# A change to a kernel

A Trainium2 kernel in Tile. Each change is traced through the code before it is run; then its result is given, and at the end why.

## The inputs

From the reference program:

~~~python
D_MODEL = 1024
BATCH = 1
SEQ = 1024
DEPTH = 1
HEAD_DIM = 64
DIL_GROUPS = ((128, 1), (512, 4), (2048, 16))
N_DIL_GROUPS = 3
A_HEADS_PER_GROUP = 4
A_HEADS = N_DIL_GROUPS * A_HEADS_PER_GROUP
A_WIDTH = A_HEADS * HEAD_DIM
A_OUT = A_HEADS_PER_GROUP * HEAD_DIM
SB_HEADS = 8
SB_WIDTH = SB_HEADS * HEAD_DIM
BLOCK = 128
ROPE_THETA = 10000.0
MEM_LEN = 256
X_HEADS = 4
X_HEAD_DIM = 128
X_WIDTH = X_HEADS * X_HEAD_DIM
D_FF = ((8 * D_MODEL // 3 + 127) // 128) * 128
CONV_WIDTH = 3
EPS = 1e-6
IN_COLS = 3 * A_WIDTH + 3 * SB_WIDTH + 2 * D_MODEL
kernel_name = "hybrid_dilated_stickbreak_gated_block"
_drawn_inputs = setup_inputs
def setup_inputs(seed: int = 0) -> dict:
    key = jax.random.key(seed)
    ks = jax.random.split(key, 20)
    f32 = jnp.float32
    def w(k, shape, fan_in):
        return jax.random.normal(k, shape, f32) * (fan_in ** -0.5)
    def gain(k, shape):
        return 1.0 + 0.02 * jax.random.normal(k, shape, f32)
    L = DEPTH
    return {
        "x": jax.random.normal(ks[0], (BATCH, SEQ, D_MODEL), f32),
        "mem": jax.random.normal(ks[1], (BATCH, MEM_LEN, D_MODEL), f32),
        "ln_mix_g": gain(ks[2], (L, D_MODEL)),
        "w_in": w(ks[3], (L, D_MODEL, IN_COLS), D_MODEL),
        "b_gate": 0.02 * jax.random.normal(ks[4], (L, 2 * D_MODEL), f32),
        "w_branch_a": w(ks[5], (L, A_OUT, D_MODEL), A_OUT),
        "w_branch_b": w(ks[6], (L, SB_WIDTH, D_MODEL), SB_WIDTH),
        "w_out": w(ks[7], (L, D_MODEL, D_MODEL), D_MODEL),
        "ln_x_g": gain(ks[8], (L, D_MODEL)),
        "ln_mem_g": gain(ks[9], (L, D_MODEL)),
        "w_xq": w(ks[10], (L, D_MODEL, X_WIDTH), D_MODEL),
        "w_xkv": w(ks[11], (L, D_MODEL, 2 * X_WIDTH), D_MODEL),
        "w_xo": w(ks[12], (L, X_WIDTH, D_MODEL), X_WIDTH),
        "ln_ffn_g": gain(ks[13], (L, D_MODEL)),
        "w_up": w(ks[14], (L, D_MODEL, 2 * D_FF), D_MODEL),
        "conv_w": w(ks[15], (L, CONV_WIDTH, 2 * D_FF), CONV_WIDTH),
        "conv_b": 0.02 * jax.random.normal(ks[16], (L, 2 * D_FF), f32),
        "w_down": w(ks[17], (L, D_FF, D_MODEL), D_FF),
        "ln_f_g": gain(ks[18], (D_MODEL,)),
    }
def setup_inputs(seed=0):
    import zlib
    import numpy as np
    out = dict(_drawn_inputs(seed))
    spreads = {}
    factors = {'ln_mix_g': 5.767,
     'b_gate': 8.0,
     'ln_x_g': 8.0,
     'ln_mem_g': 8.0,
     'ln_ffn_g': 3.783,
     'conv_b': 3.973,
     'ln_f_g': 2.902}
    for name, (base, spread) in spreads.items():
        noise = np.random.default_rng([zlib.crc32(name.encode()), seed]).standard_normal(out[name].shape)
        drawn = base * np.exp(spread * noise) if base else spread * noise
        out[name] = __import__('jax').numpy.asarray(drawn.astype(out[name].dtype))
    for name, factor in factors.items():
        out[name] = (out[name] * factor).astype(out[name].dtype)
    return out
~~~

## The kernel

This version passes the check below. Parts that the changes do not touch are left out, as marked.

~~~python
from contextlib import ExitStack
import concourse.bass as bass
import concourse.tile as tile
from concourse import mybir
from concourse._compat import with_exitstack
F32 = mybir.dt.float32
F32R = mybir.dt.float32r
AF = mybir.ActivationFunctionType
ALU = mybir.AluOpType
PSUM = bass.MemoryType.PSUM
DRAM = bass.MemoryType.DRAM
P = 128
T = 1024
D = 1024
NK = D // P
HT = 512
MEM = 256
EPS = 1e-6
NEG = -1.0e30
DIL = (1, 4, 16)
NA = 6
NS = 4
# ... lines 23 to 47 stand in the diff
        raw = bp.tile([P, n], F32, tag="wr", name="wr", bufs=3)
        nc.sync.dma_start(raw, dram)
        return raw
    def split(raw):
        n = raw.shape[1]
        hi = bp.tile([P, n], F32R, tag="wh", name="wh", bufs=4)
        lo = bp.tile([P, n], F32R, tag="wl", name="wl", bufs=4)
# ... lines 55 to 62 stand in the diff
        hi = bp.tile([P, NK, HT], F32R, tag="a2h", name="a2h", bufs=2)
        lo = bp.tile([P, NK, HT], F32R, tag="a2l", name="a2l", bufs=2)
        return hi, lo
    def mm3(ps, wl, rl, first, last):
        (wh, wo), (rh, ro) = wl, rl
        nc.tensor.matmul(ps, wh, rh, start=first, stop=False)
        nc.tensor.matmul(ps, wh, ro, start=False, stop=False)
        nc.tensor.matmul(ps, wo, rh, start=False, stop=last)
    def hilo(hi, lo, ps, scale=None):
        if scale is None:
            nc.scalar.activation(hi, ps, AF.Copy)
            nc.vector.tensor_tensor(lo, ps, f(hi), op=ALU.subtract)
# ... lines 75 to 87 stand in the diff
            tp = pp.tile([P, 512], F32, tag="tr", name="trg", bufs=2)
            for i, xn in enumerate(xns):
# ... lines 90 to 100 stand in the diff
    cst = ap.tile([P, 512], F32, name="cst")
# ... lines 102 to 149 stand in the diff
            for h in range(2):
                for kk in range(4):
# ... lines 152 to 165 stand in the diff
            if dil == 1:
                nc.scalar.activation(xs[:, h * HT:(h + 1) * HT], ps[h], AF.Copy)
            else:
                nc.scalar.activation(xs.rearrange("p (r l) -> p r l", r=dil)[:, :, h * n:(h + 1) * n],
# ... lines 170 to 201 stand in the diff
        if g not in tab:
            c = ap.tile([P, T], F32, tag="cos", name="cos")
# ... lines 204 to 209 stand in the diff
        for b in range(4):
            o = (b ^ 1) * 32
            nc.gpsimd.dma_start(xw[b * 32:(b + 1) * 32], xs[o:o + 32])
        nc.vector.tensor_tensor(xs, xs, c, op=ALU.mult)
        nc.gpsimd.tensor_tensor(xw, xw, s, op=ALU.mult)
        nc.vector.tensor_tensor(xs, xs, xw, op=ALU.add)
        return xs
    pairs = {}
    def proj_pair(p):
        st = pairs[p] = {}
        dil = DIL[p // 2] if p < NA else 1
        jq, jk, jv = (p, 6 + p, 12 + p) if p < NA else (18 + p - NA, 22 + p - NA, 26 + p - NA)
        def do_q():
            xs = evac_perm(jq, dil)
            if p < NA:
# ... lines 225 to 259 stand in the diff
        nc.vector.tensor_scalar(nm, ost[:, 128:130], -0.125, None, op0=ALU.mult)
# ... lines 261 to 290 stand in the diff
            t = t4 * 4 + q
            c = ap.tile([P, 3, 2, OW], F32, tag="kg", name="cmb", bufs=4)
            nc.gpsimd.dma_start(c.rearrange("p a b c -> p (a b c)"), o_d[t * P:(t + 1) * P, :])
            m = c[:, :, :, 128:130]
            l = c[:, :, :, 130:132]
            w = ap.tile([P, 8, 2, 2], F32, tag="cw", name="cw", bufs=2)
# ... lines 297 to 300 left out
            for g in range(3):
                nc.vector.tensor_tensor(e[:, g], m[:, g], mx, op=ALU.subtract)
            nc.scalar.activation(e.rearrange("p a b c -> p (a b c)"), e.rearrange("p a b c -> p (a b c)"), AF.Exp,
                                 scale=0.125)
            el = w[:, 4:7]
            for g in range(3):
                nc.vector.tensor_tensor(el[:, g], e[:, g], l[:, g], op=ALU.mult)
# ... lines 308 to 314 stand in the diff
                dst = y if g == 0 else ys
                for b in range(2):
                    nc.vector.tensor_tensor(dst[:, b], c[:, g, b, 0:128].rearrange("p (h d) -> p h d", h=2),
                                            e[:, g, b].unsqueeze(2).to_broadcast([P, 2, 64]), op=ALU.mult)
                if g:
                    nc.vector.tensor_tensor(y, y, ys, op=ALU.add)
            for b in range(2):
                nc.tensor.transpose(tps[b][:, q * P:(q + 1) * P], y[:, b].rearrange("p h d -> p (h d)"), ident)
        for b in range(2):
            ye = ap.tile([P, 512], F32, tag="at", name="ye", bufs=4)
            nc.scalar.activation(ye, tps[b], AF.Copy)
            nc.gpsimd.dma_start(yt_d[b, :, t4 * HT:(t4 + 1) * HT], ye)
    av_cur = {}
    def sb_unit(p, i):
        st = pairs[p]
        L = P * (i + 1)
        if i % 4 == 0:
            av_cur[p] = pp.tile([P, 512], F32, tag="av", name="avs", bufs=1)
        av = av_cur[p]
# ... lines 334 to 353 stand in the diff
            at = []
            for b0 in range(0, i + 1, 4):
                nb = min(4, i + 1 - b0)
                tp = pp.tile([P, 512], F32, tag="tr", name="tra", bufs=2)
                for b in range(nb):
                    nc.tensor.transpose(tp[:, b * P:(b + 1) * P], gg[:, (b0 + b) * P:(b0 + b + 1) * P], ident)
                s = ap.tile([P, 512], F32, tag="at", name="at", bufs=4)
# ... lines 361 to 363 left out
        for b in range(i + 1):
            for a in range(2):
                nc.tensor.matmul(av[a * 64:(a + 1) * 64, (i % 4) * P:(i % 4 + 1) * P],
                                 st["v"][:, b, a * 64:(a + 1) * 64], ats[a][b // 4][:, (b % 4) * P:(b % 4 + 1) * P],
                                 start=b == 0, stop=b == i)
        if i % 4 == 3:
            ye = ap.tile([P, 512], F32, tag="at", name="ye", bufs=4)
            nc.vector.tensor_copy(ye, av)
# ... lines 372 to 382 stand in the diff
            gemms.append((gate, (gates.pop(0),)))
        nu, ngm = len(units), len(gemms)
        if p == NA + NS - 1:
            ngm = TAIL_MIX
        k = 0
        for u, (fn, a) in enumerate(units):
# ... lines 389 to 395 left out
    def quad(name):
        return [pp.tile([P, HT], F32, tag="mm", name=name, bufs=3) for _ in range(3)] + [
            pp.tile([P, HT], F32, tag="av", name=name, bufs=1)]
    def tok_gemm(th, ch, nkg, wdram, lhs, done):
        ps = quad("mmt")
        for kg in range(nkg):
            ws = list(wchunks(wdram[ch, kg]))
            lh = [lhs(2 * kg + kk) for kk in range(2)]
            for t in range(4):
                ts_ = slice(t * P, (t + 1) * P)
                for kk in range(2):
                    lhi, llo = lh[kk]
# ... lines 408 to 430 stand in the diff
    merged = [act2(), act2()]
    for m in range(NK):
        gs = []
# ... lines 434 to 440 stand in the diff
            ws += [(wh[:, c:c + P], wl[:, c:c + P]) for c in range(0, wh.shape[1], P)]
        for th in range(2):
            hs = slice(th * HT, (th + 1) * HT)
            pa = pp.tile([P, HT], F32, tag="mm", name="pa", bufs=3)
            pbr = pp.tile([P, HT], F32, tag="mm", name="pbr", bufs=3)
            for j in range(6):
                yh, yl = yT[j]
# ... lines 448 to 450 left out
            nc.vector.tensor_tensor(gb, pbr, gb, op=ALU.mult)
            nc.vector.tensor_tensor(ga, ga, gb, op=ALU.add)
            hilo(merged[th][0][:, m], merged[th][1][:, m], ga)
    sa.close()
    hpool = ctx.enter_context(tc.tile_pool(name="hpool", bufs=1))
    h = []
    for t in range(8):
# ... lines 458 to 466 stand in the diff
            tok_gemm(th, ch, 4, w_out, lambda k: (hi[:, k], lo[:, k]), residual)
    def feat_gemm(ps, dram, n2):
        for k0, wh, wl in wchunks(dram):
# ... lines 470 to 512 stand in the diff
            for mt in range(2):
                vs = slice(hd * P, (hd + 1) * P)
                mm3(av, (VM[0][:, mt, vs], VM[1][:, mt, vs]), pl[mt], mt == 0, mt == 1)
            o.append(pair_tile("o"))
            hilo(*o[hd], av)
        for hp in range(2):
            for t in range(4):
                soft(hp, t)
            for e in range(2):
                read(hp, e)
        return o
# ... lines 524 to 556 stand in the diff
                    nc.gpsimd.tensor_copy(u[:, 0:2], carry[:, j])
                nc.scalar.activation(u[:, 2:], ps, AF.Copy)
                cw = V_CW + 3 * j
                nc.scalar.activation(y, ps, AF.Identity, scale=vec[:, cw + 2:cw + 3], bias=vec[:, V_CB + j:V_CB + j + 1])
                if th == 0:
                    nc.gpsimd.tensor_copy(carry[:, j], u[:, HT:HT + 2])
                nc.vector.scalar_tensor_tensor(y, u[:, 1:HT + 1], vec[:, cw + 1:cw + 2], y, op0=ALU.mult, op1=ALU.add)
# ... lines 564 to 591 stand in the diff
    inv = (1.0 / (np.float32(10000.0) ** (np.arange(half, dtype=np.float32) * np.float32(2.0 / 64)))).astype(np.float32)
    ang = np.arange(T, dtype=np.float32)[:, None] * inv[None, :]
    cos, sin = np.cos(ang).astype(np.float32), np.sin(ang).astype(np.float32)
    c = np.concatenate([cos, cos, cos, cos], 1).T
    s = np.concatenate([-sin, sin, -sin, sin], 1).T
    tabs = np.stack([np.stack([a.reshape(P, T // d, d).transpose(0, 2, 1).reshape(P, T) for a in (c, s)]) for d in DIL])
# ... lines 598 to 600 left out
    band = np.where((dist >= 0) & (dist <= P), 0.0, NEG)
    k = np.arange(P)[None, :]
    bd = np.where((a >= k) & (a // 64 == k // 64), 0.0, NEG)
    st = np.where(k < a, 0.0, NEG)
    consts = np.concatenate([np.eye(P), band, bd, st], 1).astype(np.float32)
    return np.ascontiguousarray(tabs.astype(np.float32)), np.ascontiguousarray(consts)
def _lay_out(i):
# ... lines 608 to 613 left out
    def tok(w):
        k, n = w.shape
        return c(w.reshape(k // 256, 2, P, n // HT, HT).transpose(3, 0, 2, 1, 4).reshape(n // HT, k // 256, P, 1024))
    def col(v):
        return v.reshape(-1, P).T
    w_in = feat(a["w_in"][0])
    w_br = c(np.concatenate([feat(a["w_branch_a"][0]), feat(a["w_branch_b"][0])], 2))
    cw = a["conv_w"][0].reshape(3, 2 * NF, P).transpose(2, 1, 0).reshape(P, -1)
    vecs = c(np.concatenate([col(a["ln_mix_g"][0]), col(a["ln_x_g"][0]), col(a["ln_mem_g"][0]), col(a["ln_ffn_g"][0]),
                             col(a["b_gate"][0]), col(a["conv_b"][0]), cw], 1))
# ... lines 624 to 630 stand in the diff
    }
def _program(arrays):
    import concourse.bacc as _bacc
    import concourse.tile as _tile
    from concourse import mybir as _mybir
    nc = _bacc.Bacc("TRN2", target_bir_lowering=False, num_devices=1)
    args = [nc.dram_tensor(f"in_{n}_dram", a.shape, _mybir.dt.from_np(a.dtype), kind="ExternalInput").ap()
            for n, a in arrays.items()]
    args.append(nc.dram_tensor("out_0_dram", (T, D), F32, kind="ExternalOutput").ap())
    with _tile.TileContext(nc, schedule_with_timeline_sim=True) as tc:
# ... lines 641 to 648 left out
~~~

## The check

Each version is built for the chip and then run in the instruction-level simulator with its race detector on. The run must end, and the outputs must be finite and agree with the reference within bounds. A version can fail by a data race, a semaphore race, a deadlock, NaN or inf, wrong values, a read of memory that it has not written, or a refusal by the build. The simulator fills memory that was never written with NaN and refuses most reads of bytes that still belong to an earlier tile. Tile gives a tile its slot at its first write; tiles of one tag take their slots in the order in which the code first writes them, while other ready work may be reordered; a deadlock over slots is found when the kernel is built.

## Change 1, to the kernel above

~~~diff
--- before.py
+++ after.py
@@ -23,25 +23,26 @@
 DFF = 2816
 NF = DFF // P
 OW = 132
-GATES = (0, 0, 0, 0, 0, 0, 1, 1, 1)
+NST = 11
+NOST = 5
+GATES = (0, 0, 0, 0, 0, 0, 0, 1, 1)
 TAIL_MIX = 4
 V_MIX, V_X, V_MEM, V_FFN, V_BG, V_CB, V_CW, V_N = 0, 8, 16, 24, 32, 48, 92, 224
 @with_exitstack
-def hybrid_layer(ctx: ExitStack, tc: tile.TileContext, x, mem, w_in, w_br, w_out, w_xq, w_xk, w_xv, w_xo, w_up,
+def hybrid_layer(ctx: ExitStack, tc: tile.TileContext, x, xT, mem, memT, w_in, w_br, w_out, w_xq, w_xk, w_xv, w_xo, w_up,
                  w_down, vecs, ln_f, consts, tabs, out):
     nc = tc.nc
     cp = ctx.enter_context(tc.tile_pool(name="cp", bufs=1))
     dp = ctx.enter_context(tc.tile_pool(name="dp", bufs=1, space=DRAM))
     bp = ctx.enter_context(tc.tile_pool(name="bp", bufs=1))
     pp = ctx.enter_context(tc.tile_pool(name="pp", bufs=1, space=PSUM))
-    skv = ExitStack()
-    kvp = skv.enter_context(tc.tile_pool(name="kvp", bufs=1, side="right"))
     ident = cp.tile([P, P], F32, name="ident")
     vec = cp.tile([P, V_N], F32, name="vec")
-    neghalf = cp.tile([P, 1], F32, name="neghalf")
+    neghalf = cp.tile([P, 8], F32, name="neghalf")
     ga_d = dp.tile([16, P, T], F32, name="ga_d")
     yt_d = dp.tile([6, P, T], F32, name="yt_d")
     o_d = dp.tile([T, NA * OW], F32, name="o_d")
+    rs_d = dp.tile([T], F32, name="rs_d")
     def f(ap):
         return ap.bitcast(F32)
     def raw_w(dram, n=1024):
@@ -55,8 +56,8 @@
         nc.scalar.activation(hi, raw, AF.Copy)
         nc.vector.tensor_tensor(lo, raw, f(hi), op=ALU.subtract)
         return hi, lo
-    def wchunks(dram, n=1024):
-        raw = raw_w(dram, n)
+    def wchunks(dram, n=1024, raw=None):
+        raw = raw_w(dram, n) if raw is None else raw
         for c in range(0, n, 512):
             yield (c // P, ) + split(raw[:, c:min(n, c + 512)])
     def act2():
@@ -75,13 +76,8 @@
         else:
             nc.scalar.activation(hi, ps, AF.Copy, scale=scale)
             nc.vector.scalar_tensor_tensor(lo, ps, scale, f(hi), op0=ALU.mult, op1=ALU.subtract)
-    def rstd_of(xt, junk):
-        ss = bp.tile([P, 1], F32, tag="ss", name="ss", bufs=4)
-        nc.scalar.activation(junk, xt, AF.Square, accum_out=ss)
-        nc.vector.tensor_scalar(ss, ss, 1.0 / D, EPS, op0=ALU.mult, op1=ALU.add)
-        rs = bp.tile([P, 1], F32, tag="rs", name="rs", bufs=4)
-        nc.gpsimd.tensor_tensor(rs, ss, neghalf, op=ALU.pow)
-        return rs
+    def rstd(ss, n=1):
+        nc.gpsimd.tensor_tensor(ss, ss, neghalf[:, :n], op=ALU.pow)
     def transpose_gain(xns, dst, gain):
         n = len(xns)
         for k in range(NK):
@@ -90,11 +86,11 @@
                 nc.tensor.transpose(tp[:, i * P:(i + 1) * P], xn[:, k * P:(k + 1) * P], ident)
             hi, lo = dst(k)
             hilo(hi, lo, tp[:, :n * P], vec[:, gain + k:gain + k + 1])
-    def normed(xt, junk, dst=None):
-        rs = rstd_of(xt, junk)
-        dst = xt if dst is None else dst
-        nc.vector.tensor_scalar(dst, xt, rs, None, op0=ALU.mult)
-        return dst
+    def row_bcast(cols, n):
+        tp = pp.tile([P, 512], F32, tag="tr", name="trr", bufs=2)
+        for i in range(n):
+            nc.tensor.transpose(tp[:, i * P:(i + 1) * P], cols[:, i:i + 1].to_broadcast([P, P]), ident)
+        return tp
     sa = ExitStack()
     ap = sa.enter_context(tc.tile_pool(name="ap", bufs=1, side="right"))
     nc.vector.memset(neghalf, -0.5)
@@ -102,48 +98,42 @@
     band = cst[:, 0:256]
     bdiag = cst[:, 256:384]
     strict = cst[:, 384:512]
-    KT = (kvp.tile([P, 4, MEM], F32R, name="kth"), kvp.tile([P, 4, MEM], F32R, name="ktl"))
-    VM = (kvp.tile([P, 2, HT], F32R, name="vmh"), kvp.tile([P, 2, HT], F32R, name="vml"))
     nT = [act2(), act2()]
-    def junk():
-        return ap.tile([P, D], F32, tag="kg", name="junk", bufs=4)
-    mts = []
-    for t in range(2):
-        mt = ap.tile([P, D], F32, tag="kg", name="mt", bufs=4)
-        nc.sync.dma_start(mt, mem[t * P:(t + 1) * P, :])
-        mts.append(mt)
+    J0 = (0, 6, 12)
+    nc.sync.dma_start(vec, vecs)
+    raw0 = [raw_w(w_in[J0[0]])]
+    ws0 = []
+    for k in range(NK):
+        xt = ap.tile([P, T], F32, tag="xs", name="xt", bufs=4)
+        nc.sync.dma_start(xt, xT[k])
+        if k < 2:
+            raw0.append(raw_w(w_in[J0[k + 1]]))
+        for h in range(2):
+            hilo(nT[h][0][:, k], nT[h][1][:, k], xt[:, h * HT:(h + 1) * HT], vec[:, V_MIX + k:V_MIX + k + 1])
     nc.sync.dma_start(ident, consts[:, 0:P])
-    nc.sync.dma_start(vec, vecs)
-    xts = []
+    nc.sync.dma_start(cst, consts[:, P:])
+    rs8 = ap.tile([P, 8], F32, name="rs8")
     for t in range(8):
-        xt = ap.tile([P, D], F32, tag="st", name="xt", bufs=9)
-        nc.sync.dma_start(xt, x[t * P:(t + 1) * P, :])
-        xts.append(xt)
-    nc.sync.dma_start(cst, consts[:, P:])
-    mT = [ap.tile([P, 4, MEM], F32R, tag="xs", name="mT", bufs=4) for _ in range(4)]
-    transpose_gain([normed(mt, junk()) for mt in mts], lambda k: (mT[k // 4][:, k % 4], mT[2 + k // 4][:, k % 4]), V_MEM)
-    def mem_k():
-        for j in range(4):
-            ps = pp.tile([P, MEM], F32, tag="mm", name="pk", bufs=3)
-            for k0, wh, wl in wchunks(w_xk[j]):
-                for kk in range(4):
-                    k, ks = k0 + kk, slice(kk * P, (kk + 1) * P)
-                    mm3(ps, (wh[:, ks], wl[:, ks]), (mT[k // 4][:, k % 4], mT[2 + k // 4][:, k % 4]), k == 0, k == NK - 1)
-            hilo(KT[0][:, j], KT[1][:, j], ps)
-    def mem_v():
-        ps = [pp.tile([P, HT], F32, tag="mm", name="pv", bufs=3) for _ in range(2)]
-        for kg in range(4):
-            for k0, wh, wl in wchunks(w_xv[kg]):
-                k = 2 * kg + k0 // 4
-                for t in range(2):
-                    ts_ = slice(t * P, (t + 1) * P)
-                    mm3(ps[t], (mT[k // 4][:, k % 4, ts_], mT[2 + k // 4][:, k % 4, ts_]), (wh, wl), k == 0, k == NK - 1)
-        for t in range(2):
-            hilo(VM[0][:, t], VM[1][:, t], ps[t])
-    for th in range(2):
-        xns = [normed(xt, junk()) for xt in xts[4 * th:4 * th + 4]]
-        transpose_gain(xns, lambda k: (nT[th][0][:, k], nT[th][1][:, k]), V_MIX)
-        (mem_v if th else mem_k)()
+        xk = ap.tile([P, D], F32, tag="kg", name="xk", bufs=4)
+        nc.sync.dma_start(xk, x[t * P:(t + 1) * P, :])
+        nc.scalar.activation(xk, xk, AF.Square, accum_out=rs8[:, t:t + 1])
+    nc.vector.tensor_scalar(rs8, rs8, 1.0 / D, EPS, op0=ALU.mult, op1=ALU.add)
+    rstd(rs8, 8)
+    rbc = ap.tile([P, T], F32, name="rbc")
+    for q in range(2):
+        nc.vector.tensor_copy(rbc[:, q * HT:(q + 1) * HT], row_bcast(rs8[:, 4 * q:4 * q + 4], 4))
+    zsc = ap.tile([P, 2, 8], F32, name="zsc")
+    nc.vector.tensor_scalar(zsc[:, 0], rs8, 0.125, None, op0=ALU.mult)
+    nc.vector.tensor_scalar(zsc[:, 1], rs8, -0.125, None, op0=ALU.mult)
+    nc.gpsimd.dma_start(rs_d.rearrange("(t p) -> p t", p=P), rs8)
+    rs_perm = {1: rs8}
+    def load_rs_perm():
+        rs_perm[4] = ap.tile([P, 8], F32, name="rs_p1")
+        rs_perm[16] = ap.tile([P, 8], F32, name="rs_p2")
+        for r in range(4):
+            nc.sync.dma_start(rs_perm[4][:, 2 * r:2 * r + 2], rs_d.rearrange("(c p r) -> r p c", c=2, r=4)[r])
+        for e in range(2):
+            nc.sync.dma_start(rs_perm[16][e * 64:(e + 1) * 64], rs_d.rearrange("(l b e) -> e l b", b=8, e=2)[e])
     def project(j):
         ps = [pp.tile([P, HT], F32, tag="mm", name="mm", bufs=3) for _ in range(2)]
         for k0, wh, wl in wchunks(w_in[j]):
@@ -152,14 +142,32 @@
                     k, ks = k0 + kk, slice(kk * P, (kk + 1) * P)
                     mm3(ps[h], (wh[:, ks], wl[:, ks]), (nT[h][0][:, k], nT[h][1][:, k]), k == 0, k == NK - 1)
         return ps
+    def project_first():
+        bank = lambda tag, bufs: pp.tile([P, HT], F32, tag=tag, name="mm0", bufs=bufs)
+        ps = [[bank("mm", 3), bank("mm", 3)], [bank("mm", 3), bank("av", 1)], [bank("zz", 2), bank("zz", 2)]]
+        for c in range(2):
+            ws = [split(raw0[j][:, c * 512:(c + 1) * 512]) for j in range(3)]
+            for kk in range(4):
+                k, ks = 4 * c + kk, slice(kk * P, (kk + 1) * P)
+                for j in range(3):
+                    for h in range(2):
+                        mm3(ps[j][h], (ws[j][0][:, ks], ws[j][1][:, ks]), (nT[h][0][:, k], nT[h][1][:, k]), k == 0,
+                            k == NK - 1)
+        return dict(zip(J0, ps))
+    ready = project_first()
+    def projected(j):
+        return ready.pop(j) if j in ready else project(j)
+    def evac_rstd(j):
+        ps = projected(j)
+        xs = ap.tile([P, T], F32, tag="xs", name="xr", bufs=4)
+        for h in range(2):
+            hs = slice(h * HT, (h + 1) * HT)
+            nc.vector.tensor_tensor(xs[:, hs], ps[h], rbc[:, hs], op=ALU.mult)
+        return xs
     def gate(j):
-        ps = project(30 + j)
-        g = ap.tile([P, T], F32, tag="xs", name="gpre", bufs=4)
-        for h in range(2):
-            nc.scalar.activation(g[:, h * HT:(h + 1) * HT], ps[h], AF.Identity, bias=vec[:, V_BG + j:V_BG + j + 1])
-        nc.gpsimd.dma_start(ga_d[j], g)
+        nc.gpsimd.dma_start(ga_d[j], evac_rstd(30 + j))
     def evac_perm(j, dil):
-        ps = project(j)
+        ps = projected(j)
         xs = ap.tile([P, T], F32, tag="xs", name="xs", bufs=4)
         n = HT // dil
         for h in range(2):
@@ -170,32 +178,37 @@
                                      ps[h].rearrange("p (l r) -> p r l", r=dil), AF.Copy)
         return xs
     def q_stacks(src):
-        qa = ap.tile([P, T], F32R, tag="st", name="qa", bufs=9)
-        qb = ap.tile([P, T], F32R, tag="st", name="qb", bufs=9)
+        qa = ap.tile([P, T], F32R, tag="st", name="qa", bufs=NST)
+        qb = ap.tile([P, T], F32R, tag="st", name="qb", bufs=NST)
         nc.scalar.activation(qa[0:64], src[0:64], AF.Copy)
         nc.scalar.activation(qb[64:128], src[64:128], AF.Copy)
         nc.vector.tensor_tensor(qa[64:128], src[0:64], f(qa[0:64]), op=ALU.subtract)
         nc.vector.tensor_tensor(qb[0:64], src[64:128], f(qb[64:128]), op=ALU.subtract)
         return qa, qb
     def k_stacks(src):
-        res = []
-        for lo, hi in ((0, 64), (64, 128)):
-            kh = ap.tile([P, T], F32R, tag="st", name="kh", bufs=9)
-            kl = ap.tile([P, T], F32R, tag="st", name="kl", bufs=9)
-            a, b = slice(lo, hi), slice(64 - lo, 128 - lo)
-            nc.scalar.activation(kh[a], src[a], AF.Copy)
-            nc.vector.tensor_tensor(kl[a], src[a], f(kh[a]), op=ALU.subtract)
-            nc.gpsimd.dma_start(kh[b], kh[a])
-            nc.gpsimd.dma_start(kl[b], kl[a])
-            res.append((kh, kl))
-        return res
-    def v_tokens(xs):
+        kl = ap.tile([P, T], F32R, tag="st", name="kl", bufs=NST)
+        kh = []
+        for r in (0, 64):
+            t = ap.tile([P, T], F32R, tag="st", name="kh", bufs=NST)
+            a, b = slice(r, r + 64), slice(64 - r, 128 - r)
+            nc.scalar.activation(t[a], src[a], AF.Copy)
+            nc.vector.tensor_tensor(kl[a], src[a], f(t[a]), op=ALU.subtract)
+            nc.gpsimd.dma_start(t[b], t[a])
+            kh.append((t, kl, a))
+        return kh
+    def qk(z, q, k, i, c0, n):
+        ql = q[:, i * P:(i + 1) * P]
+        kh, kl, rows = k
+        nc.tensor.matmul(z, ql, kh[:, c0:c0 + n], start=True, stop=False)
+        nc.tensor.matmul(z, ql[rows], kl[rows, c0:c0 + n], start=False, stop=True)
+    def v_tokens(xs, rs):
         v = ap.tile([P, 8, P], F32, tag="v", name="v", bufs=2)
         for q in range(2):
             tp = pp.tile([P, 512], F32, tag="tr", name="trv", bufs=2)
             for i in range(4):
                 nc.tensor.transpose(tp[:, i * P:(i + 1) * P], xs[:, (4 * q + i) * P:(4 * q + i + 1) * P], ident)
-            nc.vector.tensor_copy(v[:, 4 * q:4 * q + 4, :].rearrange("p a b -> p (a b)"), tp)
+            nc.vector.tensor_tensor(v[:, 4 * q:4 * q + 4, :], tp.rearrange("p (a b) -> p a b", a=4),
+                                    rs[:, 4 * q:4 * q + 4].unsqueeze(2).to_broadcast([P, 4, P]), op=ALU.mult)
         return v
     tab = {}
     def rope(xs, g):
@@ -204,6 +217,10 @@
             s = ap.tile([P, T], F32, tag="sin", name="sin")
             nc.sync.dma_start(c, tabs[g, 0])
             nc.sync.dma_start(s, tabs[g, 1])
+            rp = rbc.rearrange("p (l r) -> p r l", r=DIL[g])
+            for tb in (c, s):
+                tv = tb.rearrange("p (r l) -> p r l", r=DIL[g])
+                nc.vector.tensor_tensor(tv, tv, rp, op=ALU.mult)
             tab[g] = (c, s)
         c, s = tab[g]
         xw = ap.tile([P, T], F32, tag="xs", name="xw", bufs=4)
@@ -225,35 +242,30 @@
                 rope(xs, p // 2)
             st["q"] = q_stacks(xs)
         def do_k():
-            xs = evac_perm(jk, dil)
             if p < NA:
+                xs = evac_perm(jk, dil)
                 rope(xs, p // 2)
+            else:
+                xs = evac_rstd(jk)
             st["k"] = k_stacks(xs)
         def do_v():
-            st["v"] = v_tokens(evac_perm(jv, dil))
+            st["v"] = v_tokens(evac_perm(jv, dil), rs_perm[dil])
         return [do_q, do_k, do_v]
-    def dil_unit(p, i):
-        g = p // 2
-        st = pairs[p]
+    def dil_scores(u):
+        p, i = u["p"], u["i"]
+        g, st = p // 2, pairs[p]
         if g == 2:
             win, c0, n, mask, blocks = (i // 2) * 256, (i % 2) * P, P, bdiag, [i]
+        elif i % (8 if g == 0 else 2) == 0:
+            win, c0, n, mask, blocks = i * P, 0, P, band[:, 128:256], [i]
         else:
-            nb = 8 if g == 0 else 2
-            if i % nb == 0:
-                win, c0, n, mask, blocks = i * P, 0, P, band[:, 128:256], [i]
-            else:
-                win, c0, n, mask, blocks = (i - 1) * P, 0, 256, band, [i - 1, i]
-        nb = len(blocks)
+            win, c0, n, mask, blocks = (i - 1) * P, 0, 256, band, [i - 1, i]
         ps = pp.tile([P, 512], F32, tag="zz", name="zs", bufs=2)
         sp = ap.tile([P, 2, 256], F32, tag="kg", name="sp", bufs=4)
-        ost = ap.tile([P, OW], F32, tag="ost", name="ost", bufs=3)
+        ost = ap.tile([P, OW], F32, tag="ost", name="ost", bufs=NOST)
         nm = ap.tile([P, 2], F32, tag="nm", name="nm", bufs=3)
         for a in range(2):
-            q, (kh, kl) = st["q"][a], st["k"][a]
-            z = ps[:, a * 256:(a + 1) * 256]
-            ql = q[:, i * P:(i + 1) * P]
-            nc.tensor.matmul(z, ql, kh[:, win:win + 256], start=True, stop=False)
-            nc.tensor.matmul(z, ql, kl[:, win:win + 256], start=False, stop=True)
+            qk(ps[:, a * 256:(a + 1) * 256], st["q"][a], st["k"][a], i, win, 256)
         for a in range(2):
             nc.vector.tensor_tensor_reduce(sp[:, a, :n], ps[:, a * 256 + c0:a * 256 + c0 + n], mask, 1.0, NEG * 2,
                                            ALU.add, ALU.max, ost[:, 128 + a:129 + a])
@@ -261,30 +273,46 @@
         for a in range(2):
             nc.scalar.activation(sp[:, a, :n], sp[:, a, :n], AF.Exp, scale=0.125, bias=nm[:, a:a + 1],
                                  accum_out=ost[:, 130 + a:131 + a])
+        u.update(blocks=blocks, sp=sp, ost=ost)
+    def dil_turn(u):
+        nb, sp = len(u["blocks"]), u["sp"]
         tp = pp.tile([P, 512], F32, tag="tr", name="trp", bufs=2)
         for a in range(2):
             for b in range(nb):
                 o = (a * nb + b) * P
                 nc.tensor.transpose(tp[:, o:o + P], sp[:, a, b * P:(b + 1) * P], ident)
-        pt = ap.tile([P, 512], F32, tag="at", name="pt", bufs=4)
+        pt = u["pt"] = ap.tile([P, 512], F32, tag="at", name="pt", bufs=4)
         nc.scalar.activation(pt[:, :2 * nb * P], tp[:, :2 * nb * P], AF.Copy)
+    def dil_read(u):
+        nb, pt, v = len(u["blocks"]), u["pt"], pairs[u["p"]]["v"]
         av = pp.tile([P, 512], F32, tag="av", name="avd", bufs=1)
-        for a in range(2):
-            for b in range(nb):
+        for b in range(nb):
+            for a in range(2):
                 o = (a * nb + b) * P
-                nc.tensor.matmul(av[:, a * 64:(a + 1) * 64], pt[:, o:o + P], st["v"][:, blocks[b], a * 64:(a + 1) * 64],
+                nc.tensor.matmul(av[a * 64:(a + 1) * 64, 0:P], v[:, u["blocks"][b], a * 64:(a + 1) * 64], pt[:, o:o + P],
                                  start=b == 0, stop=b == nb - 1)
-        nc.vector.tensor_copy(ost[:, 0:128], av[:, 0:128])
+        ot = u["ot"] = ap.tile([P, P], F32, tag="ot", name="ot", bufs=2)
+        nc.scalar.activation(ot, av[:, 0:P], AF.Copy)
+    def dil_store(u):
+        p, i, ost = u["p"], u["i"], u["ost"]
+        to = pp.tile([P, 512], F32, tag="tr", name="tro", bufs=2)
+        nc.tensor.transpose(to[:, 0:P], u["ot"], ident)
+        nc.vector.tensor_copy(ost[:, 0:128], to[:, 0:P])
         cols = slice(p * OW, (p + 1) * OW)
-        if g == 0:
+        if p < 2:
             nc.gpsimd.dma_start(o_d[i * P:(i + 1) * P, cols], ost)
-        elif g == 1:
+        elif p < 4:
             r, b = i // 2, i % 2
             nc.gpsimd.dma_start(o_d.rearrange("(l r) c -> r l c", r=4)[r, b * P:(b + 1) * P, cols], ost)
         else:
             for e in range(2):
                 nc.gpsimd.dma_start(o_d.rearrange("(l r) c -> r l c", r=16)[2 * i + e, :, cols],
                                     ost[e * 64:(e + 1) * 64])
+    dil = [dict(p=n // 8, i=n % 8) for n in range(8 * NA)]
+    def dil_step(n):
+        for d, stage in enumerate((dil_scores, dil_turn, dil_read, dil_store)):
+            if 0 <= n - d < len(dil):
+                stage(dil[n - d])
     def combine(t4):
         tps = [pp.tile([P, 512], F32, tag="tr", name="trc", bufs=2) for _ in range(2)]
         for q in range(4):
@@ -308,7 +336,7 @@
             nc.vector.tensor_tensor(el[:, 0], el[:, 0], el[:, 1], op=ALU.add)
             nc.vector.tensor_tensor(el[:, 0], el[:, 0], el[:, 2], op=ALU.add)
             nc.vector.reciprocal(w[:, 7], el[:, 0])
-            y = ap.tile([P, 2, 2, 64], F32, tag="ost", name="ycmb", bufs=3)
+            y = ap.tile([P, 2, 2, 64], F32, tag="ost", name="ycmb", bufs=NOST)
             ys = ap.tile([P, 2, 2, 64], F32, tag="at", name="yscr", bufs=4)
             for g in range(3):
                 nc.vector.tensor_tensor(e[:, g], e[:, g], w[:, 7], op=ALU.mult)
@@ -334,20 +362,17 @@
         pieces = [(0, L)] if L <= 512 else ([(0, 384), (384, 640)] if L == 640 else [(0, 512), (512, L)])
         ats = []
         for a in range(2):
-            q, (kh, kl) = st["q"][a], st["k"][a]
-            ql = q[:, i * P:(i + 1) * P]
             kp = ap.tile([P, T], F32, tag="kg", name="kp", bufs=4)
             gg = ap.tile([P, T], F32, tag="kg", name="gg", bufs=4)
             for c0, c1 in pieces:
                 z = pp.tile([P, 512], F32, tag="zz", name="zz", bufs=2)
                 n = max(c1 - c0, 256)
-                nc.tensor.matmul(z[:, :n], ql, kh[:, c0:c0 + n], start=True, stop=False)
-                nc.tensor.matmul(z[:, :n], ql, kl[:, c0:c0 + n], start=False, stop=True)
+                qk(z[:, :n], st["q"][a], st["k"][a], i, c0, n)
                 n = c1 - c0
                 if c1 == L:
                     nc.vector.tensor_tensor(z[:, n - P:n], z[:, n - P:n], strict, op=ALU.add)
-                nc.scalar.activation(kp[:, c0:c1], z[:, :n], AF.Sigmoid, scale=-0.125)
-                nc.scalar.activation(gg[:, c0:c1], z[:, :n], AF.Sigmoid, scale=0.125)
+                nc.scalar.activation(kp[:, c0:c1], z[:, :n], AF.Sigmoid, scale=zsc[:, 1, i:i + 1])
+                nc.scalar.activation(gg[:, c0:c1], z[:, :n], AF.Sigmoid, scale=zsc[:, 0, i:i + 1])
             rev = kp[:, L - 1::-1] if L == T else kp[:, 0:L][:, ::-1]
             nc.vector.tensor_tensor_scan(rev, rev, rev, 1.0, op0=ALU.mult, op1=ALU.bypass)
             nc.vector.tensor_tensor(gg[:, 0:L - 1], gg[:, 0:L - 1], kp[:, 1:L], op=ALU.mult)
@@ -372,11 +397,12 @@
             nc.gpsimd.dma_start(yt_d[2 + p - NA, :, (i // 4) * HT:(i // 4 + 1) * HT], ye)
     for fn in proj_pair(0):
         fn()
+    load_rs_perm()
     gates = list(range(16))
     for p in range(NA + NS):
-        units = [(dil_unit if p < NA else sb_unit, (p, i)) for i in range(8)]
+        units = [(dil_step, (8 * p + i,)) if p < NA else (sb_unit, (p, i)) for i in range(8)]
         if p == NA:
-            units = [(combine, (0,)), (combine, (1,))] + units
+            units = [(dil_step, (8 * NA + i,)) for i in range(3)] + [(combine, (0,)), (combine, (1,))] + units
         gemms = [(fn, ()) for fn in proj_pair(p + 1)] if p + 1 < NA + NS else []
         ng = len(gates) if p == NA + NS - 1 else GATES[p]
         for _ in range(ng):
@@ -408,23 +434,37 @@
                     mm3(ps[t], (lhi[:, ts_], llo[:, ts_]), ws[kk][1:], kg == 0 and kk == 0, kg == nkg - 1 and kk == 1)
         for t in range(4):
             done(4 * th + t, ch, ps[t])
+    ssq = {}
     def residual(t, ch, ps):
         hs = h[t][:, ch * HT:(ch + 1) * HT]
         nc.vector.tensor_tensor(hs, ps, hs, op=ALU.add)
-    def norm_T(th, gain, pool):
+        if ch == 0:
+            ssq[t] = bp.tile([P, 2], F32, tag="ss", name="ss", bufs=16)
+        ss = ssq[t]
+        nc.scalar.activation(ps, hs, AF.Square, accum_out=ss[:, ch:ch + 1])
+        nc.vector.tensor_scalar(ss[:, ch:ch + 1], ss[:, ch:ch + 1], 1.0 / D, ss[:, 0:1] if ch else EPS, op0=ALU.mult,
+                                op1=ALU.add)
+        if ch:
+            rstd(ss[:, 1:2])
+    def norm_T(th, gain, scaled):
         hi, lo = act2()
         xns = []
         for t in range(4 * th, 4 * th + 4):
-            xn = pool.tile([P, D], F32, tag="xb", name="xn", bufs=8)
-            xns.append(normed(h[t], xn, xn))
+            rs = ssq[t][:, 1:2]
+            if scaled:
+                xn = xp.tile([P, D], F32, tag="xb", name="xn", bufs=NXB)
+                nc.vector.tensor_scalar(xn, h[t], rs, None, op0=ALU.mult)
+                xns.append(xn)
+            else:
+                xns.append(h[t])
+                nc.vector.tensor_scalar(rs, rs, XS, None, op0=ALU.mult)
         transpose_gain(xns, lambda k: (hi[:, k], lo[:, k]), gain)
         return hi, lo
     yT = []
     for j in range(6):
         raw = raw_w(yt_d[j])
-        tag, nb = ("st", 9) if j < 4 else ("xs", 4)
-        hi = ap.tile([P, T], F32R, tag=tag, name="yh", bufs=nb)
-        lo = ap.tile([P, T], F32R, tag=tag, name="yl", bufs=nb)
+        hi = ap.tile([P, T], F32R, tag="st", name="yh", bufs=NST)
+        lo = ap.tile([P, T], F32R, tag="st" if j else "v", name="yl", bufs=NST if j else 2)
         nc.scalar.activation(hi, raw, AF.Copy)
         nc.vector.tensor_tensor(lo, raw, f(hi), op=ALU.subtract)
         yT.append((hi, lo))
@@ -434,7 +474,7 @@
         for j in (m, 8 + m):
             g = ap.tile([P, T], F32, tag="kg", name="g", bufs=4)
             nc.sync.dma_start(g, ga_d[j])
-            nc.scalar.activation(g, g, AF.Sigmoid)
+            nc.scalar.activation(g, g, AF.Sigmoid, bias=vec[:, V_BG + j:V_BG + j + 1])
             gs.append(g)
         ws = []
         for _, wh, wl in wchunks(w_br[m], 768):
@@ -458,9 +498,57 @@
         ht = hpool.tile([P, D], F32, name=f"h{t}")
         nc.gpsimd.dma_start(ht, x[t * P:(t + 1) * P, :])
         h.append(ht)
-    sx = ExitStack()
-    xp = sx.enter_context(tc.tile_pool(name="xp", bufs=1, side="right"))
+    xp = ctx.enter_context(tc.tile_pool(name="xp", bufs=1, side="right"))
     XS = P ** -0.5
+    NXB = 14
+    NEARLY = 2
+    carry = xp.tile([P, 2 * NF, 2], F32, name="carry")
+    gF = xp.tile([P, D], F32, name="gF")
+    nc.gpsimd.dma_start(gF, bass.AP(tensor=ln_f.tensor, offset=ln_f.offset, ap=[[0, P], [1, D]]))
+    def slot(shape, dt, name):
+        return xp.tile(shape, dt, tag="xb", name=name, bufs=NXB)
+    KV = {}
+    def mem_prep():
+        KT = KV["k"] = (slot([P, 4, MEM], F32R, "kth"), slot([P, 4, MEM], F32R, "ktl"))
+        VM = KV["v"] = (slot([P, 2, HT], F32R, "vmh"), slot([P, 2, HT], F32R, "vml"))
+        mh = [slot([P, 4, MEM], F32R, "mh") for _ in range(2)]
+        ml = [slot([P, 4, MEM], F32R, "ml") for _ in range(2)]
+        for c in range(2):
+            mr = slot([P, 4, MEM], F32, "mr")
+            nc.gpsimd.dma_start(mr, memT[c])
+            for kk in range(4):
+                g = V_MEM + 4 * c + kk
+                hilo(mh[c][:, kk], ml[c][:, kk], mr[:, kk], vec[:, g:g + 1])
+        rsm = xp.tile([P, 2], F32, name="rsm")
+        for t in range(2):
+            mt = slot([P, D], F32, "mt")
+            nc.gpsimd.dma_start(mt, mem[t * P:(t + 1) * P, :])
+            nc.scalar.activation(mt, mt, AF.Square, accum_out=rsm[:, t:t + 1])
+        nc.vector.tensor_scalar(rsm, rsm, 1.0 / D, EPS, op0=ALU.mult, op1=ALU.add)
+        rstd(rsm, 2)
+        rbm = slot([P, MEM], F32, "rbm")
+        nc.vector.tensor_copy(rbm, row_bcast(rsm, 2)[:, :MEM])
+        KV["m"] = mh, ml, rsm, rbm
+    def mem_kv():
+        KT, VM, (mh, ml, rsm, rbm) = KV["k"], KV["v"], KV["m"]
+        for j in range(4):
+            ps = pp.tile([P, MEM], F32, tag="mm", name="pk", bufs=3)
+            for k0, wh, wl in wchunks(w_xk[j]):
+                for kk in range(4):
+                    k, ks = k0 + kk, slice(kk * P, (kk + 1) * P)
+                    mm3(ps, (wh[:, ks], wl[:, ks]), (mh[k // 4][:, k % 4], ml[k // 4][:, k % 4]), k == 0, k == NK - 1)
+            kf = slot([P, MEM], F32, "kf")
+            nc.vector.tensor_tensor(kf, ps, rbm, op=ALU.mult)
+            hilo(KT[0][:, j], KT[1][:, j], kf)
+        ps = [pp.tile([P, HT], F32, tag="mm", name="pv", bufs=3) for _ in range(2)]
+        for kg in range(4):
+            for k0, wh, wl in wchunks(w_xv[kg]):
+                k = 2 * kg + k0 // 4
+                for t in range(2):
+                    ts_ = slice(t * P, (t + 1) * P)
+                    mm3(ps[t], (mh[k // 4][:, k % 4, ts_], ml[k // 4][:, k % 4, ts_]), (wh, wl), k == 0, k == NK - 1)
+        for t in range(2):
+            hilo(VM[0][:, t], VM[1][:, t], ps[t], rsm[:, t:t + 1])
     def w_out_half(th):
         hi, lo = merged[th]
         for ch in range(2):
@@ -470,43 +558,46 @@
             for kk in range(4):
                 k, ks = k0 + kk, slice(kk * P, (kk + 1) * P)
                 mm3(ps, (wh[:, ks], wl[:, ks]), (n2[0][:, k], n2[1][:, k]), k == 0, k == NK - 1)
-    def pair_tile(name, tag="xb", bufs=8):
-        t = xp.tile([P, 2, HT], F32R, tag=tag, name=name, bufs=bufs)
+    def pair_tile(name):
+        t = slot([P, 2, HT], F32R, name)
         return t[:, 0], t[:, 1]
     def xq_half(n2):
         q = []
         for j in range(4):
             ps = pp.tile([P, HT], F32, tag="mm", name="pq", bufs=3)
             feat_gemm(ps, w_xq[j], n2)
-            q.append(pair_tile("q", "q", 6))
+            q.append(pair_tile("q"))
             hilo(*q[j], ps)
         return q
-    def x_att(q):
+    def x_att(th, q):
         o, pts = [], {}
+        KT, VM = KV["k"], KV["v"]
         def soft(hp, t):
             ts_ = slice(t * P, (t + 1) * P)
             z = pp.tile([P, 2, MEM], F32, tag="zz", name="zx", bufs=2)
             for e in range(2):
                 hd = 2 * hp + e
                 mm3(z[:, e], (q[hd][0][:, ts_], q[hd][1][:, ts_]), (KT[0][:, hd], KT[1][:, hd]), True, True)
+            sc = ssq[4 * th + t][:, 1:2]
             sm = xp.tile([P, 3, 2], F32, tag="sm", name="sm", bufs=4)
             nc.vector.reduce_max(sm[:, 0], z, axis=mybir.AxisListType.X)
-            nc.vector.tensor_scalar(sm[:, 0], sm[:, 0], -XS, None, op0=ALU.mult)
-            pr = xp.tile([P, 2, MEM], F32, tag="pr", name="pr", bufs=4)
+            nc.vector.tensor_scalar(sm[:, 0], sm[:, 0], sc, -1.0, op0=ALU.mult, op1=ALU.mult)
+            if t % 2 == 0:
+                pts[hp, t // 2] = slot([P, 2, 2, MEM], F32, "pr")
+            pr = pts[hp, t // 2][:, t % 2]
             for e in range(2):
-                nc.scalar.activation(pr[:, e], z[:, e], AF.Exp, scale=XS, bias=sm[:, 0, e:e + 1],
+                nc.scalar.activation(pr[:, e], z[:, e], AF.Exp, scale=sc, bias=sm[:, 0, e:e + 1],
                                      accum_out=sm[:, 1, e:e + 1])
             nc.vector.reciprocal(sm[:, 2], sm[:, 1])
             for e in range(2):
                 nc.vector.tensor_scalar(pr[:, e], pr[:, e], sm[:, 2, e:e + 1], None, op0=ALU.mult)
-            pts[hp, t] = pr
         def read(hp, e):
             hd = 2 * hp + e
             pl = []
             for mt in range(2):
                 tp = pp.tile([P, 512], F32, tag="tr", name="trx", bufs=2)
                 for t in range(4):
-                    nc.tensor.transpose(tp[:, t * P:(t + 1) * P], pts[hp, t][:, e, mt * P:(mt + 1) * P], ident)
+                    nc.tensor.transpose(tp[:, t * P:(t + 1) * P], pts[hp, t // 2][:, t % 2, e, mt * P:(mt + 1) * P], ident)
                 pl.append(pair_tile("pt"))
                 hilo(*pl[mt], tp)
             av = pp.tile([P, HT], F32, tag="zz", name="avx", bufs=2)
@@ -524,33 +615,19 @@
     def xo_half(th, o):
         for ch in range(2):
             tok_gemm(th, ch, 2, w_xo, lambda k: o[k], residual)
-    w_out_half(0)
-    n2 = [norm_T(0, V_X, xp)]
-    w_out_half(1)
-    n2.append(norm_T(1, V_X, xp))
-    q0 = xq_half(n2[0])
-    o0 = x_att(q0)
-    q1 = xq_half(n2[1])
-    o1 = x_att(q1)
-    xo_half(0, o0)
-    n3 = [norm_T(0, V_FFN, xp)]
-    xo_half(1, o1)
-    n3.append(norm_T(1, V_FFN, xp))
-    sx.close()
-    skv.close()
-    mp = ctx.enter_context(tc.tile_pool(name="mp", bufs=1, side="right"))
-    carry = mp.tile([P, 2 * NF, 2], F32, name="carry")
-    gF = mp.tile([P, D], F32, name="gF")
-    nc.gpsimd.dma_start(gF, bass.AP(tensor=ln_f.tensor, offset=ln_f.offset, ap=[[0, P], [1, D]]))
-    def up_half(th):
-        acts = []
-        for fi in range(NF):
+    def up_pair(th, fp, acts):
+        if fp < NEARLY:
+            a2 = xp.tile([P, 2, HT], F32, tag="act", name="act", bufs=NEARLY)
+        else:
+            a2 = slot([P, 2, HT], F32, "act")
+        for e in range(2):
+            fi = 2 * fp + e
             ys = []
             for j in (fi, NF + fi):
                 ps = pp.tile([P, HT], F32, tag="mm", name="pu", bufs=3)
                 feat_gemm(ps, w_up[j], n3[th])
-                u = mp.tile([P, HT + 2], F32, tag="u", name="u", bufs=2)
-                y = mp.tile([P, HT], F32, tag="y", name="y", bufs=4)
+                u = xp.tile([P, HT + 2], F32, tag="u", name="u", bufs=2)
+                y = xp.tile([P, HT], F32, tag="y", name="y", bufs=4)
                 if th == 0:
                     nc.gpsimd.memset(u[:, 0:2], 0.0)
                 else:
@@ -564,28 +641,50 @@
                 nc.vector.scalar_tensor_tensor(y, u[:, 0:HT], vec[:, cw:cw + 1], y, op0=ALU.mult, op1=ALU.add)
                 ys.append(y)
             nc.scalar.activation(ys[0], ys[0], AF.Silu)
-            a = mp.tile([P, HT], F32, tag="act", name="act", bufs=NF)
-            nc.vector.tensor_tensor(a, ys[0], ys[1], op=ALU.mult)
-            acts.append(a)
-        return acts
-    def final(t, ch, ps):
-        residual(t, ch, ps)
-        if ch == 0:
-            return
-        junk = mp.tile([P, D], F32, tag="fo", name="fo", bufs=2)
-        rs = rstd_of(h[t], junk)
-        nc.vector.scalar_tensor_tensor(junk, h[t], rs, gF, op0=ALU.mult, op1=ALU.mult)
-        nc.sync.dma_start(out[t * P:(t + 1) * P, :], junk)
+            nc.vector.tensor_tensor(a2[:, e], ys[0], ys[1], op=ALU.mult)
+            acts.append(a2[:, e])
     def down_half(th, acts):
+        fo = bp.tile([P, 4, D], F32, tag="a2h", name="fo", bufs=2)
         def lhs(k):
-            hi = mp.tile([P, HT], F32R, tag="ah", name="ah", bufs=3)
-            lo = mp.tile([P, HT], F32R, tag="al", name="al", bufs=3)
-            hilo(hi, lo, acts[k])
-            return hi, lo
+            hl = pair_tile("ahl")
+            hilo(*hl, acts[k])
+            return hl
+        def final(t, ch, ps):
+            residual(t, ch, ps)
+            hs = slice(ch * HT, (ch + 1) * HT)
+            ft = fo[:, t % 4]
+            nc.vector.tensor_tensor(ft[:, hs], h[t][:, hs], gF[:, hs], op=ALU.mult)
+            if ch:
+                rs = ssq[t][:, 1:2]
+                nc.vector.tensor_scalar(ft[:, 0:HT], ft[:, 0:HT], rs, None, op0=ALU.mult)
+                nc.scalar.activation(ft[:, HT:], ft[:, HT:], AF.Copy, scale=rs)
+                nc.sync.dma_start(out[t * P:(t + 1) * P, :], ft)
         for ch in range(2):
             tok_gemm(th, ch, NF // 2, w_down, lhs, final)
-    for th in range(2):
-        down_half(th, up_half(th))
+    NP_ = NF // 2
+    mem_prep()
+    w_out_half(0)
+    n2 = [norm_T(0, V_X, False)]
+    mem_kv()
+    q0 = xq_half(n2[0])
+    o0 = x_att(0, q0)
+    w_out_half(1)
+    n2.append(norm_T(1, V_X, False))
+    xo_half(0, o0)
+    n3 = [norm_T(0, V_FFN, True)]
+    q1 = xq_half(n2[1])
+    o1 = x_att(1, q1)
+    acts = [[], []]
+    for fp in range(NEARLY + 1):
+        up_pair(0, fp, acts[0])
+    xo_half(1, o1)
+    n3.append(norm_T(1, V_FFN, True))
+    for fp in range(NEARLY + 1, NP_):
+        up_pair(0, fp, acts[0])
+    down_half(0, acts[0])
+    for fp in range(NP_):
+        up_pair(1, fp, acts[1])
+    down_half(1, acts[1])
 def _tables():
     import numpy as np
     half = 32
@@ -624,7 +723,8 @@
     tabs, consts = _tables()
     xkv = a["w_xkv"][0]
     return {
-        "x": c(a["x"][0]), "mem": c(a["mem"][0]), "w_in": w_in, "w_br": w_br, "w_out": tok(a["w_out"][0]),
+        "x": c(a["x"][0]), "xT": c(a["x"][0].T.reshape(NK, P, T)), "mem": c(a["mem"][0]),
+        "memT": c(a["mem"][0].reshape(MEM, 2, 4, P).transpose(1, 3, 2, 0)), "w_in": w_in, "w_br": w_br, "w_out": tok(a["w_out"][0]),
         "w_xq": feat(a["w_xq"][0]), "w_xk": feat(xkv[:, :512]), "w_xv": tok(xkv[:, 512:])[0],
         "w_xo": tok(a["w_xo"][0]), "w_up": feat(a["w_up"][0]), "w_down": tok(a["w_down"][0]),
         "vecs": vecs, "ln_f": c(a["ln_f_g"]), "consts": consts, "tabs": tabs,
~~~

### Trace

1. The hunks in order.
   - Constants NST=11 and NOST=5; GATES gives p=6 no gate; new inputs `xT`, `memT`; `kvp` removed; `neghalf` becomes [P,8]; DRAM `rs_d` added.
   - `wchunks` takes a ready raw tile. `rstd_of` and `normed` are replaced by `rstd` and `row_bcast` (tag `tr`).
   - Start-up: `nT` comes from raw `xT` times gain; `rs8`, `rbc`, `zsc` and `rs_perm` are added.
   - `project_first` uses mm x3, av x1, zz x2. `evac_rstd` is added; the gate bias moves to the later Sigmoid.
   - `k_stacks` uses three `st` tiles with a shared `kl`, read by `qk`; `v_tokens` and `rope` absorb rstd.
   - Dilated attention becomes four staged functions (`ost`, `at`, `ot`, `av`, `tr`). `sb_unit` uses `zsc`.
   - Residual sums go into `ssq` (16 `ss` slots); `norm_T` has two forms; `yT` uses `st` and `v`.
   - `xp` serves the whole tail with 14 `xb` slots and 2 `act` slots; memory K/V moves there; `fo` uses `a2h`; phases are reordered; the host adds xT and memT.

2. Inputs. `x.T.reshape(NK,P,T)` gives `xT[k]` as [128,1024]. `memT` is reshape (256,2,4,128), transpose (1,3,2,0), giving (2,128,4,256), which matches `mr`. The dict order x, xT, mem, memT, w_in equals the signature. `vec` is loaded before the first `hilo` and `ident` before `row_bcast`; Tile tracks both reads.

3. Is rstd applied once per operand? Gates: `evac_rstd`, stored, bias added later inside Sigmoid. Dilated q and k: `c` and `s` are multiplied by `rbc` viewed "(l r) -> r l", the permutation of `tabs`. Stick-breaking k: `evac_rstd`; its q is raw and `zsc[:, x, i:i+1]` carries rstd of token 128i+p. V: `rs`. Each is applied exactly once.

4. `rs_perm`. For dil 4, block 2r+c, partition p is l=128c+p, token 4l+r = 512c+4p+r, as "(c p r) -> r p c" gives. For dil 16, block b, partition 64e+l is token 16l+2b+e, as "(l b e) -> e l b" gives. `load_rs_perm` runs after pair 0; dil 4 is first looked up for pair 2. `rs_d` is a Tile tile, so the loads wait on the write. Its 4-byte runs are slow descriptors only.

5. `row_bcast`: input [n,m]=rs8[n,i], so its transpose holds rs8[n,i] at column n on every partition. Four calls fill 512 columns; the memory form fills 256 and reads `[:, :MEM]`.

6. `project_first` holds six banks of mm3, av1, zz2; `tr` holds the other two, so all eight are accounted for. Each j,h pair has its own bank. The first chunk takes 3 of 4 `wh` slots; the second waits only on first-chunk matmuls already traced. `ready.pop` drains 0, 6, 12 before other mm users.

7. Does `qk` give the three products? qa is hi in 0:64 and lo in 64:128; kh is hi in both halves: (qh+ql)kh. The second matmul is qa[0:64] by kl[0:64], qh·kl. Head b has hi at 64:128 and kl[64:128]. Both halves of `kl` are written by the r loop.

8. Could the 64-row matmuls collide in one bank? In `dil_scores` the order is full a, rows 0:64 a, full b, rows 64:128 b, all in one zz bank. The Trainium skill's PSUM page reports collisions between different row tiles of one tiling mode. The two half matmuls are never adjacent: the full-array one, needing all rows, sits between them. Matmuls start and complete in program order by the TensorE page. The start of b clears bits after group a has stopped, harmlessly.

9. `dil_read` interleaves two open groups, but on partitions 0:64 and 64:128 of `av`. The zero region is per quadrant, so neither clears the other. Output is [d, query]; `ot` is transposed back to [query, d], the old `ost` layout.

10. Pipeline trips. n=0: scores 0. n=3: scores 3, turn 2, read 1, store 0. Four `ost` are live of 5; `ot` needs 2 of 2. n=48: turn 47, read 46, store 45; n=50: store 47; then combine reads `o_d`. At a pair boundary, the old `v` is read through the second unit; the pacing lines of the gemms are left out, yet those reads depend on nothing in the new pair's `v`. `st`: 5+5 are live of 11, and old ones free after scores. `yT` needs 6 hi + 5 lo = 11 `st` plus one `v` slot, exactly fitting.

11. `xb` slots. mem_kv: mh, ml 4, rbm 1, KT and VM 4, kf transient. x_att: KT/VM 4, q 4, pr 2, pt 2, o 2 would come to 14 even if all were live at once in hp=0; q0, q1 and the first pr tiles are free for hp=1. Is the last one stuck? Even with all of them counted as live, o[1] would be the fourteenth and that slot exists. Before xo_half(1): o1 4 plus one act pair. down_half: 9 act pairs leave 5 for `ahl`, two per kg. No cycle. `a2h`: merged, n2, n3, fo each follow the last read of an earlier occupant, including n2[1] after w_out_half(1).

12. Scaling in the tail. `residual` builds ss0/D+EPS, then ss1/D+ss0, then pow. norm_T unscaled multiplies by XS; `x_att` uses it before xo_half allocates new `ssq` for those t. Bias is -max·sc. VM is scaled by token partition, KT by `rbm` along tokens. `final` writes both halves of `ft` before rs scales them; each half is scaled once. `carry` is fully written by the th=0 pairs before th=1 reads.

13. Space, tail: cp 1440; bp 12288+16384+65536+512=94720; hpool 32768; xp 352+4096+32+57344+8192+4160+8192+128=82496. Sum 211424 against about 212,800, so about 1,400 bytes remain. Attention phase: added are st 8192, rbc 4096, ost 2048, ot 1024 and under 1 KiB of small tiles; removed is kvp 16384, so it shrinks below the passing code.

14. Engine legality. gpsimd `pow` touches SBUF only; Square into `ps` is a 4-byte PSUM write on ScalarE; no VectorE line takes two PSUM inputs. `ws0` is unused.

15. Weighing. No fault follows from the printed lines. The riskiest access is the pair of half-row matmuls in one zz bank, closed by the full matmul `nc.tensor.matmul(z, ql, kh[...], start=True...)` between them. The tight items are 14 of 14 `xb` slots and about 1,400 spare bytes. The forecast is a pass, with some doubt over build rules for space and for 4-byte strided DMAs.

Verdict before the run: it passes the check (chance of passing: 79 in 100).

### Result

The version failed with a data race.

~~~text
PsumBankConflict: PSUM bank conflict (core 0): PE WRITE(zs_501) and the earlier PE WRITE(zs_501) both use PSUM bank 6, partitions 0-31, and nothing orders them: the earlier instruction is PE instruction #219 and engine PE is only synchronized with PE instructions through #206. PSUM collision: two Tensor Engine matmuls from different row tiles (stationary operands at SBUF partitions 0 and 64, tiling mode 64x128) write the same PSUM bank quadrant (partitions 0-127 and 0-127) without ordering. The PE array runs different row tiles of one tiling mode concurrently; on trn2 this is NRT error 1004 (PSUM_COLLISION) at 4 or more fp32 columns per matmul and silently wrong sums at 1-2 columns.
Prior Instruction I-506 :  PE Matmult wait:S[DVE_49]>=42 out=[dt.float32@zs_501_set:[[512, 128], [1, 256]]] in=[dt.float32r@kl_391_set:[[1024, 64], [1, 256]], dt.float32r@qa_374_set:[[1024, 64], [1, 128]]] start_tensor_calc=False stop_tensor_calc=True tile_size=(64, 128) tile_position=(0, 0) 
Current Instruction I-508 :  PE Matmult wait:S[DVE_49]>=44 out=[dt.float32@zs_501_set+256:[[512, 128], [1, 256]]] in=[dt.float32r@kl_391_set+65536:[[1024, 64], [1, 256]], dt.float32r@qb_375_set+65536:[[1024, 64], [1, 128]]] start_tensor_calc=False stop_tensor_calc=True tile_size=(64, 128) tile_position=(64, 0)  update:S[PE_49]++1
~~~

## Trying a fix

Both writes named are the second matmul of `qk` in one `dil_scores` unit. I-506 takes `qa` and `kl` on partitions 0:64, tile position (0, 0), into columns 0:256 of `zs_501`. I-508 takes `qb` and `kl` on 64:128, position (64, 0), into columns 256:512 of the same bank. The shared-`kl` line `ql[rows], kl[rows, c0:c0 + n]` made these different row tiles; before, all 128 rows were contracted. Step 8 relied on the full matmul between them, but program order is no wait for the earlier row tile, as the message's #219 against #206 shows. The repair must keep row tiles 0 and 64 out of one unsynchronised bank. One `zz` tile per head does so and keeps the shared `kl`. `sb_unit` already gives each head its own `z`; `dil_read` splits columns, not rows.

~~~diff
--- before.py
+++ after.py
@@ -261,12 +261,12 @@
         else:
             win, c0, n, mask, blocks = (i - 1) * P, 0, 256, band, [i - 1, i]
-        ps = pp.tile([P, 512], F32, tag="zz", name="zs", bufs=2)
+        ps = [pp.tile([P, 512], F32, tag="zz", name="zs", bufs=2) for _ in range(2)]
         sp = ap.tile([P, 2, 256], F32, tag="kg", name="sp", bufs=4)
         ost = ap.tile([P, OW], F32, tag="ost", name="ost", bufs=NOST)
         nm = ap.tile([P, 2], F32, tag="nm", name="nm", bufs=3)
         for a in range(2):
-            qk(ps[:, a * 256:(a + 1) * 256], st["q"][a], st["k"][a], i, win, 256)
+            qk(ps[a][:, 0:256], st["q"][a], st["k"][a], i, win, 256)
         for a in range(2):
-            nc.vector.tensor_tensor_reduce(sp[:, a, :n], ps[:, a * 256 + c0:a * 256 + c0 + n], mask, 1.0, NEG * 2,
+            nc.vector.tensor_tensor_reduce(sp[:, a, :n], ps[a][:, c0:c0 + n], mask, 1.0, NEG * 2,
                                            ALU.add, ALU.max, ost[:, 128 + a:129 + a])
         nc.vector.tensor_scalar(nm, ost[:, 128:130], -0.125, None, op0=ALU.mult)
~~~

Each head writes its own bank, and a later `zz` tile in that bank waits for the reduction that read the earlier scores, so row tiles 0 and 64 never meet there unordered. PSUM stays at eight banks: three `mm`, one `av`, two `zz`, two `tr`. A unit now needs both `zz` slots; the preceding unit's reductions free them without needing the new tiles, so no cycle appears. The failing run had passed the build. The doubt lies in later instructions that the first race hid. Chance of passing: 80 in 100.

The patched version passed the check.

The pass confirms that separate `zs` banks remove the conflict, and that the second `zz` slot per unit brings no deadlock. The patched version was not run on a chip. It removes the reported conflict and keeps the shared `kl`. It gives up an overlap: one unit now fills both `zz` slots, so the complete scores of two units can no longer be held there at once. The printed code shows no other place to mend.

## Why change 1 failed

The deciding rule is in the message and in the Trainium skill's PSUM page: software must order different row tiles that write one bank, and disjoint columns do not help. The kernel before the change held `kl` in both halves and contracted all 128 rows in both matmuls, so it had no row tiles. Head 1's full-array matmul is issued between the two half-row ones; whether it keeps them apart on a chip is unclear (not run).

The trace in hindsight. Step 8 named the exact pair and closed it wrongly: "The two half matmuls are never adjacent: the full-array one, needing all rows, sits between them." It took an intervening matmul and program order as ordering between row tiles. The PSUM page it cites leaves different row tiles of one bank for software to synchronise, so that argument could not close the question. The printed code has no reader between the two `qk` calls that would make PE wait for the first.

Step 15 repeated the closure. Step 9's `av` case differs: its operands span all 128 partitions, and only the column tiles differ. The `qk` calls of `sb_unit`, which no step checked for this hazard, take a separate `zz` tile for each head and piece, and a reused slot waits for its readers. The patched version gives `dil_scores` the same protection. The byte sum of step 13 recounts correctly to 211424.

To carry over. When a change cuts matmuls to different row tiles of one tiling mode, as here to partitions 0:64 and 64:128, list every pair of such row tiles that writes the same quadrant of one PSUM bank, and require separate banks or quadrants, or a real wait or an explicit drain between them; disjoint columns, queue order or a full-array matmul between them does not satisfy the check.
